# A change to a kernel

A Trainium2 kernel in raw Bass. Each change is traced through the code before it is run; then its result is given, and at the end why.

## The inputs

From the reference program:

~~~python
D_MODEL = 1024
BATCH = 1
SEQ = 256
DEPTH = 1
D_MIX = D_MODEL
GDN_HEADS = 4
GDN_HEAD_DIM = 128
GDN_WIDTH = GDN_HEADS * GDN_HEAD_DIM
CONV_WIDTH = 5
CHUNK = 64
SWA_HEADS = 8
SWA_HEAD_DIM = 64
SWA_WIDTH = SWA_HEADS * SWA_HEAD_DIM
DILATION_PATTERNS = ((128, 1), (512, 4), (2048, 16))
BAND_BLOCK = 64
REL_BUCKETS = 32
REL_MAX_DISTANCE = 1024
D_FF = 2816
EPS = 1e-6
NEG_BIG = -1e30
SPLITS = (3 * GDN_WIDTH, GDN_WIDTH, 2 * GDN_HEADS, 2 * GDN_HEADS, 3 * SWA_WIDTH)
N_IN = sum(SPLITS)
DEPTH_2 = 2
CTX_LEN = 256
GRID_W = 64
HALF = 0.5
N_ADA = 9
CONV_CH = 384
CONV_K = 31
N_HEADS = 8
Q_LORA = 384
KV_LORA = 256
QK_NOPE = 64
QK_ROPE = 32
V_DIM = 64
ROPE_AXIS = QK_ROPE // 2
ROPE_BASE = 10000.0
ATTN_SCALE = (QK_NOPE + QK_ROPE) ** -0.5
Q_BLOCK = 128
FOURIER_GROUPS = 4
FOURIER_GROUP_CH = 128
FOURIER_WIDTH = FOURIER_GROUPS * FOURIER_GROUP_CH
MIX_WIDTH = 2 * CONV_CH + Q_LORA + KV_LORA + QK_ROPE + FOURIER_WIDTH
N_BRANCH = 3
_drawn_inputs = setup_inputs
def setup_inputs(seed=0):
    out = dict(first_inputs(seed))
    for name, value in second_inputs(seed + 1).items():
        if name != "x":
            out[name + "_2"] = value
    return out
def setup_inputs(seed=0):
    import zlib
    import numpy as np
    out = dict(_drawn_inputs(seed))
    spreads = {}
    factors = {'ffn1_norm': 5.448,
     'mix_norm': 4.137,
     'gdn_norm_w': 6.761,
     'q_norm_w': 8.0,
     'k_norm_w': 8.0,
     'rel_bias': 3.091,
     'ffn2_norm': 7.583,
     'final_norm': 2.769,
     'ctx_2': 4.593,
     'g_ffn1_2': 8.0,
     'g_mix_2': 8.0,
     'b_dw_2': 33.544,
     'ln_g_conv_2': 44.355,
     'ln_b_conv_2': 47.88,
     'b_pw_conv_2': 31.231,
     'g_qnorm_2': 8.0,
     'w_uq_2': 2.726,
     'g_kvnorm_2': 8.0,
     'b_fourier_2': 34.124,
     'b_bgate_2': 23.101,
     'g_ffn2_2': 8.0,
     'g_final_2': 7.767}
    for name, (base, spread) in spreads.items():
        noise = np.random.default_rng([zlib.crc32(name.encode()), seed]).standard_normal(out[name].shape)
        drawn = base * np.exp(spread * noise) if base else spread * noise
        out[name] = jnp.asarray(drawn.astype(out[name].dtype))
    for name, factor in factors.items():
        out[name] = (out[name] * factor).astype(out[name].dtype)
    return out
~~~

## The kernel

This version passes the check below. Parts that the changes do not touch are left out, as marked.

~~~python
import math
from contextlib import ExitStack
from dataclasses import dataclass
import numpy as np
import concourse.bass as bass
from concourse import mybir
F32 = mybir.dt.float32
F32R = mybir.dt.float32r
ALU = mybir.AluOpType
ACT = mybir.ActivationFunctionType
AX = mybir.AxisListType.X
D, T, FF = 1024, 256, 2816
NF = FF // 128
EPS = 1e-6
UC = 1024
NR, NH, AHEAD = 4, 3, 2
# ... lines 17 to 25 left out
    at, out = 0, {}
# ... lines 27 to 77 left out
    def get(self):
        assert not all(self.held)
        while self.held[self.n % len(self.held)]:
            self.n += 1
        i = self.n % len(self.held)
        self.n += 1
        self.held[i] = True
        return Place(i, self.free[i])
# ... lines 86 to 90 left out
    def done(self, place, *events):
        self.free[place.i], self.held[place.i] = events, False
# ... lines 93 to 123 left out
        for _ in range(min(start, width - len(active))):
# ... lines 125 to 153 left out
def beside(main, *others):
    for _ in rounds((main, *others), 1 + len(others)):
        pass
class Plan:
    def __init__(self):
        self.steps, self.units, self.at = [], [], 0
        self.PS, self.TM, self.SM = Ring(8), Ring(7), Ring(8)
        self.SS, self.RB = Ring(1), Ring(2)
        self.view, self.lastU = "U0", None
# ... lines 163 to 167 left out
    def add(self, kind, **f):
        self.steps.append(Step(kind, **f))
    def weights(self, pieces):
        units, unit, n = [], [], 0
        for p in pieces:
            if n + p[3] > UC:
                units.append((n, unit))
                unit, n = [], 0
            unit.append((p, n))
            n += p[3]
        units.append((n, unit))
        out = []
        for n, unit in units:
            for i, (p, c) in enumerate(unit):
                out.append((len(self.units), c, p[3], i == len(unit) - 1))
            self.units.append((self.at, n, unit))
            self.at += 128 * n
        return tuple(out)
    def raw_only(self, u):
        return self.units[u][2][0][0][0][:3] == "adt"
    def with_splits(self):
        cut = [u for u in range(len(self.units)) if not self.raw_only(u)]
        place = {u: i for i, u in enumerate(cut)}
        steps, used, done, top, late = [], set(), 0, 0, []
        self.slot = {u: i % NH for u, i in place.items()}
        self.ring = {u: i % NR for u, i in place.items()}
        self.cut = cut
        self.rows = [u for u in range(len(self.units)) if self.raw_only(u)]
        self.over = {u: cut[i - NH] if i >= NH else None for u, i in place.items()}
        for s in self.steps:
            if s.kind == "fetch":
                turns = [s.u]
            elif s.kind == "ahead":
                turns = [top + 1]
            else:
                turns = sorted({wt[0] for wt in s.wts} & place.keys())
            for u in turns:
# ... lines 205 to 211 stand in the diff
            while late and (not late[0][0] or late[0][1] in turns and s.kind not in ("fetch", "ahead")):
                steps.append(Step("split_lo", u=late.pop(0)[1]))
            if s.kind not in ("fetch", "ahead"):
                steps.append(s)
                used |= {wt[0] for wt in s.wts if wt[3]}
# ... lines 217 to 219 left out
    def gemm(self, key, pieces, n, m=128, x=None, need=(), wts=None, b=None, **f):
        b = b or self.PS.get()
        self.add("gemm", key=key, wts=wts or self.weights(pieces), x=x or self.view, n=n, m=m, b=b, need=need, **f)
        if not x:
            self.lastU = ("mm", key)
        return b
    def fetch(self, pieces):
        wts = self.weights(pieces)
        self.add("fetch", u=wts[-1][0])
        return wts
    def pair(self, keys, wts, n, need):
        b, b2 = self.PS.get(), self.PS.get()
        self.add("pair", key=keys, wts=wts, x=self.view, n=n, b=b, b2=b2, need=need)
        self.lastU = ("mm", keys[1])
        self.add("ahead")
        return b, b2
    def begin(self, keys, pieces, order, need, first_st):
        wts, h = self.weights(pieces[0]), order[0]
        b, b2 = self.PS.get(), self.PS.get()
# ... lines 239 to 243 left out
        for _ in range(4):
            next(between, None)
        one = self.weights(pieces[1])
        b3 = self.gemm((keys[2], "first"), None, 256, wts=again(one), o=256 * h)
        for _ in between:
# ... lines 249 to 251 left out
        self.gemm(keys[2], None, 256, wts=one, b=b3, o=256 * h)
# ... lines 253 to 255 left out
        for m, wts in tiles:
# ... lines 257 to 260 left out
        for m, wts in tiles:
# ... lines 262 to 275 left out
        for _ in work:
# ... lines 277 to 282 left out
    def x_add(self, key, n, b, gate, o=0):
        self.add("x_add", key=key, n=n, o=o, b=b, arg=gate)
        self.PS.done(b, ("x_add", key))
    def ada(self, n, junk):
        for l, b in [next(self.adas) for _ in range(n)]:
            self.add("ada", key=(l, b), arg=(l, b) not in self.hold, wts=self.weights([(f"adt{l}", b, 0, 1024)]), need=junk[0].after + junk[1].after)
# ... lines 289 to 295 stand in the diff
            self.add("norm", key=(name, k), n=256, t=t, rb=rb, need=(wait_u,))
            if k:
                self.add("norm_lo", key=(name, k - 1), n=256, t=late)
                self.TM.done(late, ("ul", (name, k - 1)))
            late = t
            if k == 5:
# ... lines 302 to 308 stand in the diff
        for k in range(8):
            t = self.TM.get()
            self.add(kind, key=(name, k, h), n=256, o=256 * h, x=view, t=t, rb=rb, need=(wait_u,), arg=(l, i))
            if k:
                self.add("anorm_lo", key=(name, k - 1, h), n=256, o=256 * h, x=view, t=late, arg=(l, i))
                self.TM.done(late, ("ul", (name, k - 1, h)))
            late = t
            if k < 7:
                yield
        self.add("anorm_lo", key=(name, 7, h), n=256, o=256 * h, x=view, t=late, arg=(l, i))
        self.TM.done(late, ("ul", (name, 7, h)))
        yield
    def halves(self, name):
        return [tuple(("ul", (name, k, h)) for k in range(8)) for h in range(2)]
    def first_of(self, p):
        return [(p + x, k, 0, 128) for k in range(8) for x in "gu"]
# ... lines 325 to 341 stand in the diff
                self.ada(share(turns + 1) - share(turns), junk)
                turns += 1
        self.add("exp_table")
        stat = stat or Stat(self, p, n)
        for m in range(8 if n == 256 else 7):
            if m > 5 and beside:
                for _ in range(4):
                    next(beside)
# ... lines 350 to 355 stand in the diff
            self.TM.done(t, *([("ada_x", self.last_ada)] if self.last_ada else []))
# ... lines 357 to 383 stand in the diff
            yield from self.ada_half(*norm, 0, rb, "fnorm")
            for k in range(8):
                self.add("final1", key=k, rb=rb)
            self.RB.done(rb, ("final1", 7))
            self.RB.done(rc, ("nt", ("n10", 7, 1)))
        self.block2(self.begin_ffn("f10", (1, 0), self.halves("n10"), state))
    def block2(self, begun):
        olds = ("mm", ("f2", "d", 7))
        for l in range(2):
# ... lines 393 to 395 left out
            norm = (f"nm{l}", l, 1, self.lastU, "U0" if l else "U1")
# ... lines 397 to 400 left out
            norm = (f"n2{l}", l, 2, self.lastU, "U0" if l else "U1")
            self.view = norm[-1]
            if l:
# ... lines 404 to 408 left out
                keys = [(p, "g", 0), (p, "u", 0)]
                begun = dict(zip(keys, self.pair(keys, wts, n, self.halves(norm[0])[0])))
                olds = ("mm", (f"wout{l}", 7))
            else:
                wout = lambda m: [(f"wout{l}", k, 128 * m, 128) for k in range(8)]
                second = self.seam((f"wout{l}",), [(m, wout(m)) for m in (5, 6, 7)], f"Y{l}", (), (l, 1), stat, norm)
                begun = self.begin_ffn(p, (0, 1), self.halves(norm[0]), second)
                olds = ("mm", (f"wout{l}", 7, 1))
            stat = self.ffn(p, n, begun, (l, 2), (olds,))
            if not l:
                norm = ("n11", 1, 0, self.lastU, "U1")
                second = self.seam((p, "d"), [(7, self.down(p, 7))], p, (), (l, 2), stat, norm)
                begun = self.begin_ffn("f11", (0, 1), self.halves("n11"), second)
                olds = ("mm", (p, "d", 7, 1))
# ... lines 423 to 443 stand in the diff
        def conv_silu(g):
            while not set(range(4 * g, 4 * g + 4)) <= done:
                yield
            self.add("conv_silu", key=g)
            yield ("A", 1050),
            silued.add(g)
        def gate(h):
# ... lines 451 to 472 left out
        def decay():
            yield from PS.room(2)
            yield from TM.room()
            b, b2, t = PS.get(), PS.get(), TM.get()
# ... lines 477 to 503 left out
        def by_token(i, base, dst):
# ... lines 505 to 507 left out
            b = PS.get()
            self.add("tok_tr", key=(i, base), b=b)
            yield ("P", 1100),
            self.add("tok_out", key=(i, base), b=b, arg=dst, need=(old,))
            PS.done(b, ("tok_out", (i, base)))
            yield ("D", 680),
        def attn_qk(j):
            yield from PS.room(2)
            yield from TM.room(2)
            b = self.gemm(("qk", j), win(2064 + 128 * j), 256)
            t, t2 = TM.get(), TM.get()
            self.add("qk_sq", key=j, b=b, t=t)
            yield split + (("P", 2750), ("A", 400))
            yield from PS.room()
            b2 = PS.get()
            self.add("qk_sum", key=j, t=t, t2=t2, b=b2)
            TM.done(t, ("qk_mm", j))
            PS.done(b2, ("qk_ln", j))
            yield ("P", 430), ("A", 410), ("A", 410)
# ... lines 527 to 531 left out
        def attn_v():
            yield from PS.room(2)
            b, b2 = PS.get(), PS.get()
# ... lines 535 to 576 left out
        def band_out(c):
            while not {2 * c, 2 * c + 1} <= oh:
                yield
            yield from PS.room()
            b = PS.get()
# ... lines 582 to 588 stand in the diff
        first_o, roots = {}, []
        self.add("gain_root")
        self.add("neg", x="UO")
        def delta(order, d):
            i = order if d == 0 else 1 - order
# ... lines 594 to 671 left out
        for _ in rounds([*[delta(o, d) for o in range(2) for d in range(2)], gates(), context()], 6):
# ... lines 673 to 681 left out
        wout = lambda ms, ks: [("wout", k, 128 * m, 128) for m in ms for k in ks]
        banks, need = {}, tuple(("ol", k // 2) if k < 4 else ("bl", k - 4) for k in range(8))
# ... lines 684 to 696 left out
        stat = Stat(self, "wout", 256)
        for m in range(8):
            if m % 2 == 0:
                wts = self.weights(wout((m, m + 1), range(4)))
            b = self.gemm(("wout", m), None, 256, x="UO", need=need, wts=wts[m % 2 * 4:m % 2 * 4 + 4], b=banks[m], start=False,
                          lag=7)
# ... lines 703 to 708 stand in the diff
        PS, TM, SM = self.PS, self.TM, self.SM
        win = lambda c: [(f"win{l}", k, c, 128) for k in range(8)]
        self.add("mix2_load", key=l, n=n, need=(old,))
        QR, KR, PT, AR = Ring(3), Ring(3), Ring(2), Ring(3)
        keys = [("cg", l, 0), ("ca", l, 0), ("cg", l, 1)]
        pieces = [[(f"win{l}", k, c, 128) for k in range(8) for c in (384, 0)], win(512)]
        ctx = iter(())
        if l:
            wts, b, b2 = self.weights(pieces[0]), PS.get(), PS.get()
# ... lines 718 to 721 left out
            first = dict(zip(keys, (b, b2)))
        else:
            first = self.begin(keys, pieces, (0, 1), need, second)
# ... lines 725 to 783 left out
        prepared, todo, krt, begun, gated = {}, {}, set(), [], {}
        def attention():
# ... lines 786 to 850 left out
            def soft(h, s):
# ... lines 852 to 854 left out
                k0, nk = (0, 512) if s == 0 else (256, 256)
# ... lines 856 to 942 left out
        def branch(i, x, wname, nk, done, alone, some=2):
# ... lines 944 to 979 left out
        stat = Stat(self, f"wout{l}", n)
# ... lines 981 to 986 left out
class Stat:
    def __init__(self, plan, name, n, kind="sq"):
        self.p, self.name, self.n, self.i, self.late, self.kind = plan, name, n, 0, None, kind
        self.w = 512 if kind == "sq2" else n
        self.ss, self.halves, self.ended = plan.SS.get(), {}, 0
    def add_(self, src, k, *need):
        p = self.p
        if self.i == 0:
            p.add(self.kind, key=(self.name, 0), n=self.n, x=src, arg=k, t=None, rb=self.ss, need=need)
        else:
            self.settle()
            t = p.TM.get()
            p.add(self.kind, key=(self.name, self.i), n=self.n, x=src, arg=k, t=t, need=need)
            self.late = t
        self.i += 1
# ... lines 1002 to 1008 left out
    def half(self, h, src, m, need):
        p = self.p
        self.settle()
        last, late = self.halves.get(h, (("sq_add", (self.name, self.i - 1)), None))
# ... lines 1013 to 1017 left out
        t, key = p.TM.get(), (self.name, m, h)
# ... lines 1019 to 1030 left out
    def rsqrt_half(self, h, count, rb=None):
        p, name = self.p, (self.name, h)
        last, (key, t) = self.halves[h]
        b = self.ones(name, last, ("sq", key), 256, 256 * h, t)
        rb = rb or p.RB.get()
# ... lines 1036 to 1042 left out
    def rsqrt(self, count, ring=None, o=0):
        p = self.p
        ring = ring or p.RB
        b, rb = self.whole(), ring.get()
        p.add("root", key=self.name, n=self.n, o=o, b=b, rb=rb, arg=(count, "TM" if ring is p.TM else "RB"))
        p.PS.done(b, ("st_ln", self.name))
        return Norm(rb.i, rb.after, self.name)
    def rsqrt_final(self):
        p = self.p
        b, rb = self.whole(), p.RB.get()
# ... lines 1053 to 1055 left out
def again(wts):
    return tuple((u, c, m, False) for u, c, m, _ in wts)
@dataclass(frozen=True)
class Norm(Place):
    name: object
DELTA = {"delta_mm": ("dl_e1", "dl_e2", "dl_e3", "dl_e4", "dl_kkm", "dl_kqm", "dl_tr", "dl_wt0", "dl_y1", "dl_pm", "dl_wm", "dl_wtm",
# ... lines 1062 to 1068 stand in the diff
    def __init__(self):
        self.count, self.value, self.sem = {}, {}, {}
    def up(self, event, *keys, by=1):
        name = SHARED.get(event, event)
        self.count[name] = self.count.get(name, 0) + by
        for k in keys:
            self.value[event, k] = self.count[name]
        return self.sem.get(name), by
    def landed(self, event, *keys):
        return self.up(event, *keys, by=16)
    def at(self, event, key):
        return SHARED.get(event, event), self.value[event, key] if self.sem else 1
# ... lines 1081 to 1087 left out
    def wait_ge(self, name, value):
        if self.seen.get(name, 0) < value:
            self.seen[name] = value
            if self.S.sem:
                self.eng.wait_ge(self.S.sem[name], value)
    def each(self, events):
        for name, key in events:
            self.wait_ge(*self.S.at(name, key))
# ... lines 1096 to 1104 left out
def program(plan, nc, stack, wstream, cols, consts, consts2, bias, xin, cvec, out):
    S = Signals()
    up, at, landed = S.up, S.at, S.landed
    def sb(name, shape, dt=F32, st=None):
        return (st or stack).enter_context(nc.sbuf_tensor(name, shape, dt))
    X = sb("X", [128, 8, 512])
    U = sb("U", [128, 2 * 4096 + 64], F32R)
# ... lines 1112 to 1122 left out
    w_raw = sb("w_raw", [128, NR, UC])
# ... lines 1124 to 1127 left out
    HI = {f"U{i}": U[:, 48 - 48 * i:4144 - 48 * i].rearrange("p (k t) -> p k t", k=8) for i in range(2)}
    LO = {f"U{i}": U[:, 4144 - 48 * i:8240 - 48 * i].rearrange("p (k t) -> p k t", k=8) for i in range(2)}
# ... lines 1130 to 1138 left out
        HI[name], LO[name] = sb(name + "H", shape, F32R, st), sb(name + "L", shape, F32R, st)
    hidden("f1", 256)
    with ExitStack() as st:
# ... lines 1142 to 1148 left out
        with ExitStack() as s2:
            CV = sb("CV", [128, 12, 260], F32, s2)
            QB = sb("QB", [128, 8, 256], F32, s2)
            VB = sb("VB", [128, 2, 512], F32, s2)
            BW = sb("BW", [128, 8, 384], F32, s2)
            PT1 = sb("PT", [128, 3, 2, 256], F32, s2)
            OT1 = sb("OT1", [128, 2, 512], F32, s2)
# ... lines 1156 to 1161 stand in the diff
    for l in range(2):
        n = 512 if l == 0 else 256
        ns = n // 256
        if l:
            hidden("f11", 512)
# ... lines 1167 to 1202 left out
    def col(name, k=0, n=1):
        return PC[:, COL[name][0] + k:COL[name][0] + k + n]
# ... lines 1205 to 1207 left out
    def PS(b, n=512, m=128):
        return banks[b.i][0:m, 0:n]
    def TM(t, n=512, m=128):
        return tmp[0:m, t.i, 0:n]
    def RB(rb, n=512, m=128, o=0):
        return ssb[0:m, 1 + rb.i, o:o + n]
# ... lines 1214 to 1227 left out
    def delta(key):
        order, d = key
# ... lines 1230 to 1258 left out
    def used(u):
        return at("ada" if plan.raw_only(u) else "mm", ("unit", u))
    def source(u):
        start, n, _ = plan.units[u]
        return bass.AP(tensor=wstream.tensor, offset=start, ap=[[n, 128], [1, n]])
    def tensor(pe):
        w = Waits(pe, S)
        for s in plan.steps:
# ... lines 1267 to 1512 left out
            elif k == "soft":
                l, h, s_, i = s.key
                QK, qs = M2[l]["QK"], 256 * s_ + 128 * i
                k0, nk = (0, 512) if s_ == 0 else (256, 256)
# ... lines 1517 to 1529 left out
            elif k == "pv":
                l, h, s_ = s.key
                k0, nk = (0, 512) if s_ == 0 else (256, 256)
# ... lines 1533 to 1568 left out
    def scalar(act):
        w, table = Waits(act, S), None
        for s in plan.steps:
# ... lines 1572 to 1611 left out
            elif k == "root":
                o = TM(s.rb, s.n) if s.arg[1] == "TM" else RB(s.rb, s.n, o=s.o)
                w.wait_ge(*at("st", s.key))
                w.each(s.rb.after)
                act.activation(o, PS(s.b, s.n), ACT.Ln, scale=1.0 / s.arg[0], bias=EPS).then_inc(*up("st_ln", s.key))
                w.wait_ge(*at("st_ln", s.key))
                act.activation(o, o, ACT.Exp, scale=-0.5).then_inc(*up("st_exp", s.key))
            elif k == "neg":
                w.wait_ge(*at("c1", 0))
                w.wait_ge(*at("cn", 0))
                act.activation(neg(s), ident, ACT.Copy, scale=-1e30)
                act.activation(HI[s.x][:, 0:2, :], two(CN[:, 0:512]), ACT.Copy).then_inc(*up("neg", 0))
            elif k == "gain_root":
                v = MODT[:, 296:304]
                w.wait_ge(*at("cols", 0))
                act.activation(v, col("final_norm", 0, 8), ACT.Square).then_inc(*up("gain_a", 0))
# ... lines 1628 to 1630 left out
                act.activation(v, v, ACT.Exp, scale=0.5).then_inc(*up("gain_root", 0))
            elif k == "roots":
                r = [RB(s.rb, 256, o=o) for o in (0, 256)]
                w.wait_ge(*at("st", s.key))
                w.each(s.rb.after)
                act.activation(r[1], PS(s.b)[:, 256:512], ACT.Ln, scale=1.0 / D, bias=EPS * EPS).then_inc(*up("st_ln", s.key))
                w.wait_ge(*at("st_ln", s.key))
                act.activation(r[1], r[1], ACT.Exp, scale=-0.5).then_inc(*up("st_exp", s.key))
# ... lines 1639 to 1644 stand in the diff
                act.activation(HI[s.x][:, s.key[1], 0:s.n], TM(s.t, s.n), ACT.Copy).then_inc(*up("uh", s.key))
            elif k in ("anorm", "fnorm"):
                (l, i), (_, j, h) = s.arg, s.key
                w.wait_ge(*at("nt", s.key))
                w.each(s.need)
                act.activation(HI[s.x][:, j, s.o:s.o + 256], TM(s.t, 256), ACT.Identity,
# ... lines 1651 to 1668 stand in the diff
                               scale=col("conv_w", 5 * s.key)).then_inc(*up("tap0", s.key))
            elif k == "conv_silu":
                v = CQ[:, 4 * s.key:4 * s.key + 4, :]
                for j in range(4 * s.key, 4 * s.key + 4):
                    w.wait_ge(*at("tap", (j, 4)))
                act.activation(v, v, ACT.Silu).then_inc(*up("conv_silu", s.key))
            elif k == "gate_in":
                w.wait_ge(*at("mm", ("in", 12 + s.key)))
                w.each(s.need)
                act.activation(ZG[:, s.key, :], PS(s.b, 256), ACT.Copy).then_inc(*up("gate_in", s.key))
            elif k == "gate_silu":
                w.wait_ge(*at("gate_in", 3))
                act.activation(ZG[:], ZG[:], ACT.Silu).then_inc(*up("gate_silu", 0))
            elif k == "decay_tr":
                w.wait_ge(*at("mm", "decay"))
                w.each(s.t.after)
                act.activation(TM(s.t)[0:16, 0:256], PS(s.arg)[0:16, 0:256], ACT.Copy).then_inc(*up("decay_f", 0))
            elif k == "decay_exp":
# ... lines 1687 to 1689 left out
                act.activation(GAI[2], GAI[1], ACT.Exp, scale=-1.0).then_inc(*up("dec_e", 1))
# ... lines 1691 to 1695 left out
                act.activation(GAI[4], AB(s.b)[:, :, 8:16], ACT.Exp, scale=-1.0).then_inc(*up("dec_e", 3))
# ... lines 1697 to 1733 left out
            elif k == "band_o":
# ... lines 1735 to 1738 left out
                for i in range(2):
                    e = act.activation(OT1[:, i, 64 * h:64 * h + 64], PS(s.b)[:, 64 * i:64 * i + 64], ACT.Copy,
                                       scale=SM(s.sm, 6 + i, 7 + i))
# ... lines 1742 to 1805 left out
            elif k == "lat":
# ... lines 1807 to 1809 left out
                act.activation(HI[f"{x.upper()}{l}"][:, j, :], PS(s.b, s.n), ACT.Copy,
                               scale=col(f"{s.arg}{l}", j)).then_inc(*up("lat_hi", s.key))
# ... lines 1812 to 1838 left out
            elif k == "soft_o":
# ... lines 1840 to 1842 left out
                for i, sm in enumerate(s.arg):
                    w.wait_ge(*at("soft_r", (*s.key, i)))
                    e = act.activation(by_token(l, 2 * s_ + i)[:, 64 * h:64 * h + 64], PS(s.b)[:, 64 * i:64 * i + 64], ACT.Copy,
                                       scale=SM(sm, 3, 4))
# ... lines 1847 to 1860 left out
            elif k == "four_z":
                w.wait_ge(*at("mm", ("fz", *s.key)))
                w.each(s.t.after)
                act.activation(TM(s.t, s.n), PS(s.b, s.n), ACT.Copy).then_inc(*up("four_z", s.key))
            elif k == "four_o":
# ... lines 1866 to 1868 left out
                act.activation(HI[f"FO{l}"][:, j, :], PS(s.b, s.n), ACT.Copy).then_inc(*up("fo_hi", s.key))
            elif k == "bgate":
                l, m, i = s.key
                w.wait_ge(*at("mm", ("bg", l, m, i)))
                w.each(s.t.after)
                act.activation(TM(s.t, s.n), PS(s.b, s.n), ACT.Sigmoid,
                               bias=col(f"b_bg{l}", 8 * i + m)).then_inc(*up("bgate", s.key))
            elif k == "branch" and s.key[2] == 0:
                l, m, i = s.key
                w.wait_ge(*at("y_sum", (l, m)))
                act.activation(HI[f"Y{l}"][:, m, :], TM(s.t, s.n), ACT.Copy).then_inc(*up("yh", (l, m)))
    def vector(dve):
        w = Waits(dve, S)
        for s in plan.steps:
            k = s.kind
            if k == "ada":
                (l, b), u = s.key, s.wts[0][0]
                slot = plan.rows.index(u) % 2
                raw = w_ada[:, slot, :]
# ... lines 1888 to 1896 left out
            elif k == "split_lo":
                u, n = s.u, plan.units[s.u][1]
                w.wait_ge(*at("w_hi", u))
                dve.tensor_tensor(w_lo[:, plan.slot[u], 0:n], w_raw[:, plan.ring[u], 0:n],
                                  w_hi[:, plan.slot[u], 0:n].bitcast(F32), ALU.subtract).then_inc(*up("w_lo", u))
            elif k == "sq_add":
                o = ssb[:, 0, s.o:s.o + s.n]
# ... lines 1904 to 1909 stand in the diff
                w.each(s.t.after)
                dve.scalar_tensor_tensor(out=TM(s.t, s.n), in0=X[:, s.key[1], 0:s.n], scalar=col(s.key[0], s.key[1]),
                                         in1=RB(s.rb, s.n), op0=ALU.mult, op1=ALU.mult).then_inc(*up("nt", s.key))
            elif k == "norm_lo":
                w.wait_ge(*at("uh", s.key))
                dve.tensor_tensor(LO[s.x][:, s.key[1], 0:s.n], TM(s.t, s.n), HI[s.x][:, s.key[1], 0:s.n].bitcast(F32),
                                  ALU.subtract).then_inc(*up("ul", s.key))
            elif k in ("anorm", "fnorm"):
                (l, i), (_, j, h), c = s.arg, s.key, slice(s.o, s.o + 256)
                w.wait_ge(*at("st_exp", s.rb.name))
# ... lines 1920 to 1926 left out
                dve.scalar_tensor_tensor(out=TM(s.t, 256), in0=X[:, j, c], scalar=gain, in1=root, op0=ALU.mult,
                                         op1=ALU.mult).then_inc(*up("nt", s.key))
            elif k == "anorm_lo":
                (l, i), (_, j, h), c = s.arg, s.key, slice(s.o, s.o + 256)
                w.wait_ge(*at("uh", s.key))
                dve.scalar_tensor_tensor(
                    out=LO[s.x][:, j, c], in0=TM(s.t, 256), scalar=MOD[:, l, 24 * i + j, h:h + 1],
                    in1=HI[s.x][:, j, c].bitcast(F32), op0=ALU.add, op1=ALU.subtract).then_inc(*up("ul", s.key))
# ... lines 1935 to 1942 stand in the diff
            elif k == "x_add":
                w.wait_ge(*at("mm", s.key))
                m = s.key[1] if s.key[1] != "d" else s.key[2]
                if s.arg is None:
                    dve.scalar_tensor_tensor(out=X[:, m, 0:s.n], in0=PS(s.b, s.n), scalar=0.5, in1=X[:, m, 0:s.n],
                                             op0=ALU.mult, op1=ALU.add).then_inc(*up("x_add", s.key))
                else:
                    l, i = s.arg
                    for o in range(0, s.n, 256):
                        h, c = (s.o + o) // 256, slice(s.o + o, s.o + o + 256)
                        dve.scalar_tensor_tensor(
                            out=X[:, m, c], in0=PS(s.b)[:, c],
                            scalar=DER[:, l, 3 + i, m, h:h + 1], in1=X[:, m, c], op0=ALU.mult,
                            op1=ALU.add).then_inc(*up("x_add", s.key))
            elif k == "x_add1":
                m = s.key[1]
                w.wait_ge(*at("mm", s.key))
                dve.tensor_tensor(X[:, m, 0:256], X[:, m, 0:256], PS(s.b, 256), ALU.add).then_inc(*up("x_add", s.key))
            elif k == "derive":
# ... lines 1962 to 1965 left out
                w.wait_ge(*at("cols", 0))
# ... lines 1967 to 1974 left out
                if s.key == (0, 0):
                    w.wait_ge(*at("der", s.key))
                    dve.tensor_tensor(MODT[:, 288:296], DER[:, 0, 0, :, 0:1].rearrange("p k v -> p (k v)"),
                                      col("final_norm", 0, 8), ALU.mult).then_inc(*up("gains", 0))
# ... lines 1979 to 2107 left out
                    dve.tensor_copy(SD[d], PS(s.b)).then_inc(*up("dl_s", s.key))
# ... lines 2109 to 2111 left out
                        dve.tensor_copy(OS[:, :, ck], h4(PS(s.b))).then_inc(*up("dl_os", s.key))
                    else:
                        w.wait_ge(*at("dl_os", s.arg))
                        dve.tensor_tensor(OS[:, :, ck], OS[:, :, ck], h4(PS(s.b)), ALU.add).then_inc(*up("dl_os", s.key))
# ... lines 2116 to 2268 left out
    def gpsimd(pool):
        w = Waits(pool, S)
        for s in plan.steps:
            k = s.kind
            if k == "mix1_load":
                w.each(s.need)
                pool.memset(CV[:, :, 0:2], 0.0)
                pool.memset(CV[:, :, 258:260], 0.0).then_inc(*up("cv_pad", 1))
# ... lines 2277 to 2306 left out
            elif k == "mix2_load":
                l, VC = s.key, M2[s.key]["VC"]
                w.each(s.need)
                pool.memset(VC[:, :, :, 0:15], 0.0)
                pool.memset(VC[:, :, :, 271:286], 0.0).then_inc(*up("vc_pad", (l, 1)))
# ... lines 2312 to 2322 stand in the diff
        for i, u in enumerate(plan.rows[:2]):
            sp.dma_start(w_ada[:, i, :], source(u)).then_inc(*landed(f"a{i}", u))
        more, rows = plan.cut[NR:], plan.rows[2:]
        for s in plan.steps:
            if s.kind == "split_lo" and more:
                u = more.pop(0)
                w.wait_ge(*at("w_lo", s.u))
                sp.dma_start(w_raw[:, plan.ring[u], 0:plan.units[u][1]], source(u)).then_inc(*landed(f"w{plan.ring[u]}", u))
            elif s.kind == "ada" and s.arg and rows:
# ... lines 2332 to 2334 left out
                sp.dma_start(w_ada[:, i, :], source(u)).then_inc(*landed(f"a{i}", u))
            elif s.kind == "rows" and rows:
                w.each(s.need)
                for u in (rows.pop(0), rows.pop(0)):
                    i = plan.rows.index(u) % 2
                    sp.dma_start(w_ada[:, i, :], source(u)).then_inc(*landed(f"a{i}", u))
        for k in range(8):
            w.wait_ge(*at("final2", k))
            sp.dma_start(out[:, 256 * k:256 * k + 256], X[:, k, 0:256]).then_inc(*landed("out", k))
# ... lines 2344 to 2347 left out
    with nc.Block() as block:
        @block.sync
        def _(eng):
            sync(eng)
        @block.scalar
        def _(eng):
            scalar(eng)
        @block.vector
        def _(eng):
            vector(eng)
        @block.gpsimd
        def _(eng):
            gpsimd(eng)
        @block.tensor
        def _(eng):
            tensor(eng)
def host_arrays(inputs):
# ... lines 2365 to 2382 left out
    plan = Plan()
    units, total = plan.units, plan.at
    stream = np.empty(total, np.float32)
    for at, n, ps in units:
# ... lines 2387 to 2392 left out
    c1 = {"ffn1_norm": fm(a["ffn1_norm"][0]), "mix_norm": fm(a["mix_norm"][0]), "ffn2_norm": fm(a["ffn2_norm"][0]),
# ... lines 2394 to 2407 left out
    cols = np.empty((128, ncol), np.float32)
    for name, (at, n) in COL.items():
# ... lines 2410 to 2431 left out
~~~

## The check

Each version is built for the chip and then run in the instruction-level simulator with its race detector on. The run must end, and the outputs must be finite and agree with the reference within bounds. A version can fail by a data race, a semaphore race, a deadlock, NaN or inf, wrong values, a read of memory that it has not written, or a refusal by the build. The simulator fills memory that was never written with NaN and refuses most reads of bytes that still belong to an earlier tile. The race detector takes semaphore waits and drains, with what follows from them, as order. Queue order serves between TensorE's matmuls and transposes, except in the row-tile case below; on another engine it does not order a compute instruction's write after an earlier compute instruction's read, whatever the distance. It also counts as data races, when nothing orders them, two engines on one PSUM bank and 32-partition quadrant, reads included; two matmuls from different row tiles of one tiling mode into one bank and quadrant; and two Pool instructions in which different Q7 cores both read or both write the same 16 partitions, the cores being counted from each operand's start partition. A wait on an engine's compute instruction covers its earlier compute instructions. Most reads of SBUF or PSUM bytes last written under another tensor's name are refused, padding included.

## Change 1, to the kernel above

~~~diff
--- before.py
+++ after.py
@@ -205,7 +205,7 @@
                 used |= {wt[0] for wt in s.wts if wt[3] and wt[0] < u}
                 at = place[u] if u in place else place[top] + 1
                 top = max(top, u) if s.kind != "ahead" else top
-                while done < min(at + AHEAD + 1, len(cut)) and (done < NH or cut[done - NH] in used):
+                while done < min(at + (s.n if s.kind == "fetch" and s.n else AHEAD + 1), len(cut)) and (done < NH or cut[done - NH] in used):
                     steps.append(Step("split_hi", u=cut[done]))
                     late.append([s.lag, cut[done]])
                     done += 1
@@ -289,7 +289,18 @@
             self.last_ada = (l, b)
             if b % 24 == 23:
                 self.add("derive", key=(l, b // 24))
-    def norm_to_u(self, name, rb, wait_u):
+    def raw(self, name, view, k, *need):
+        self.add("raw", key=(name, k), x=view, need=need)
+    def raw_begin(self, name, view, keys, wts, stat):
+        need = tuple(("ul", ("raw", name, k)) for k in range(8))
+        b = [self.PS.get() for _ in range(4)]
+        f = dict(x=view, n=256, need=need)
+        self.add("pair", key=(), wts=wts[0][:8], b=b[0], b2=b[1], **f)
+        rb = stat.rsqrt(D)
+        self.add("pair", key=keys[:2], wts=wts[0][8:], k0=4, b=b[0], b2=b[1], **f)
+        self.add("pair", key=keys[2:], wts=wts[1], b=b[2], b2=b[3], **f)
+        return rb, dict(zip(keys, b))
+    def norm_to_u(self, name, rb, wait_u, *done):
         late = None
         for k in range(8):
             t = self.TM.get()
@@ -302,7 +313,7 @@
                 self.add("ahead")
         self.add("norm_lo", key=(name, 7), n=256, t=late)
         self.TM.done(late, ("ul", (name, 7)))
-        self.RB.done(rb, ("nt", (name, 7)))
+        self.RB.done(rb, ("nt", (name, 7)), *done)
         return tuple(("ul", (name, k)) for k in range(8))
     def ada_half(self, name, l, i, wait_u, view, h, rb, kind="anorm"):
         late = None
@@ -325,17 +336,20 @@
     def begin_ffn(self, p, order, need, first_st):
         return self.begin([(p, "g", 0), (p, "u", 0), (p, "g", 1)],
                           [self.first_of(p), [(p + "g", k, 128, 128) for k in range(8)]], order, need, first_st)
+    def second_of(self, p):
+        return [(p + x, k, 128, 128) for k in range(8) for x in "gu"]
     def down(self, p, m):
         return [(p + "d", k, 128 * m, 128) for k in range(NF)]
-    def ffn(self, p, n, begun, gate, old, stat=None, beside=None):
+    def ffn(self, p, n, begun, gate, old, stat=None, beside=None, raw=None, rb=None):
         turns, share = 0, lambda i: min(i * ADA[p] // ADAS[p], ADA[p])
         junk = self.TM.take(5, 6)
         for j in range(NF):
             g, u = (begun.get((p, x, j)) or self.gemm((p, x, j), [(p + x, k, 128 * j, 128) for k in range(8)], n)
                     for x in "gu")
             t = self.TM.get()
-            self.add("ffn_h", key=(p, j), n=n, b=g, b2=u, t=t, need=old)
-            self.PS.done(g, ("silu", (p, j)))
+            late = rb if j < 2 else None
+            self.add("ffn_h", key=(p, j), n=n, b=g, b2=u, t=t, need=old, rb=late)
+            self.PS.done(g, ("g_r" if late else "silu", (p, j)))
             self.PS.done(u, ("hm", (p, j)))
             self.TM.done(t, ("hl", (p, j)))
             if j:
@@ -350,6 +364,8 @@
             b = self.gemm((p, "d", m), self.down(p, m), n, x=p, need=tuple(("hl", (p, k)) for k in range(NF)))
             self.x_add((p, "d", m), n, b, gate)
             stat.add_("X", m, ("x_add", (p, "d", m)))
+            if raw:
+                self.raw(*raw, m, ("x_add", (p, "d", m)))
             self.ada(share(turns + 1) - share(turns), junk)
             turns += 1
         for t in junk:
@@ -357,27 +373,33 @@
         return stat
     def whole(self):
         self.add("load")
+        wts = [self.weights(self.first_of("f1")), self.weights(self.second_of("f1"))]
+        for k in range(4):
+            self.raw("ffn1_norm", "UO", k, ("x", 0))
+        self.add("fetch", u=wts[0][0][0], n=1)
+        for k in range(4, 8):
+            self.raw("ffn1_norm", "UO", k, ("x", 1))
+        self.add("fetch", u=wts[0][-1][0])
         stat = Stat(self, "x", 256)
         for k in range(8):
-            stat.add_("X", k, ("x", 0))
-        wts = self.fetch(self.first_of("f1"))
-        rb = stat.rsqrt(D)
-        need = self.norm_to_u("ffn1_norm", rb, None)
+            stat.add_("X", k, ("x", k // 4))
+        rb, begun = self.raw_begin("ffn1_norm", "UO", [("f1", x, j) for j in range(2) for x in "gu"], wts, stat)
+        self.norm_to_u("ffn1_norm", rb, None, ("hm", ("f1", 1)))
         self.add("cs")
-        keys = [("f1", "g", 0), ("f1", "u", 0)]
-        stat = self.ffn("f1", 256, dict(zip(keys, self.pair(keys, wts, 256, need))), None, ())
-        wts = self.fetch([("win", k, 128 * j, 128) for k in range(8) for j in range(2)])
-        rb = stat.rsqrt(D)
-        need = self.norm_to_u("mix_norm", rb, self.lastU)
-        rc, stat = self.mix1(wts, need)
-        wts = self.fetch(self.first_of("f2"))
-        rb = stat.rsqrt(D)
-        need = self.norm_to_u("ffn2_norm", rb, self.lastU)
-        keys = [("f2", "g", 0), ("f2", "u", 0)]
-        begun = dict(zip(keys, self.pair(keys, wts, 256, need)))
+        stat = self.ffn("f1", 256, begun, None, (), raw=("mix_norm", "UO"), rb=rb)
+        pieces = [[("win", k, 128 * (j + i), 128) for k in range(8) for i in range(2)] for j in (0, 2)]
+        wts = [self.weights(pieces[0]), self.weights(pieces[1])]
+        self.add("fetch", u=wts[0][-1][0])
+        rb, first = self.raw_begin("mix_norm", "UO", [("in", j) for j in range(4)], wts, stat)
+        self.norm_to_u("mix_norm", rb, self.lastU, ("conv_r", 3))
+        rc, stat = self.mix1(first, rb)
+        wts = [self.weights(self.first_of("f2")), self.weights(self.second_of("f2"))]
+        self.add("fetch", u=wts[0][-1][0])
+        rb, begun = self.raw_begin("ffn2_norm", "UR", [("f2", x, j) for j in range(2) for x in "gu"], wts, stat)
+        self.norm_to_u("ffn2_norm", rb, self.lastU, ("hm", ("f2", 1)))
         norm = ("n10", 0, 0, ("mm", ("f2", "u", NF - 1)), "U1")
         stat = Stat(self, "f2", 256, "sq2")
-        stat = self.ffn("f2", 256, begun, None, (("mm", ("wout", 7)),), stat, self.ada_half(*norm, 1, rc))
+        stat = self.ffn("f2", 256, begun, None, (("mm", ("wout", 7)),), stat, self.ada_half(*norm, 1, rc), rb=rb)
         self.view = "U1"
         def state():
             rb = stat.rsqrt_final()
@@ -423,21 +445,20 @@
         rb = stat.rsqrt(D)
         for k in range(8):
             self.add("final2", key=k, rb=rb)
-    def mix1(self, wts, need):
+    def mix1(self, first, rb):
         self.add("mix1_load", need=(("mm", ("f1", "d", 7)),))
         win = lambda c, m=128: [("win", k, c, m) for k in range(8)]
         PS, TM, SM = self.PS, self.TM, self.SM
         PT = Ring(3)
-        first = self.pair([("in", 0), ("in", 1)], wts, 256, need)
         done, silued, qk, kv, qn, vb = set(), set(), [], [], set(), []
         old, split, oh = ("mm", ("f1", "d", 7)), (("A", 1050), ("D", 1250)), set()
         def conv(j):
-            if j > 1:
+            if j > 3:
                 yield from PS.room()
-            b = first[j] if j < 2 else self.gemm(("in", j), win(128 * j), 256)
-            self.add("conv_in", key=j, b=b, need=(old,))
-            PS.done(b, ("conv_in", j))
-            yield split + (("P", 2750), ("A", 380))
+            b = first["in", j] if j < 4 else self.gemm(("in", j), win(128 * j), 256)
+            self.add("conv_in", key=j, b=b, need=(old,), rb=rb if j < 4 else None)
+            PS.done(b, ("conv_in" if j > 3 else "conv_r", j))
+            yield split + (("P", 2750), ("A", 380)) if j > 3 else (("D", 420),)
             self.add("conv_taps", key=j, need=(old,))
             yield ("A", 500), ("D", 1940)
             done.add(j)
@@ -582,7 +603,7 @@
             self.add("band_out", key=c, b=b, x="UO")
             PS.done(b, ("bl", c))
             yield ("P", 540), ("A", 300), ("D", 420)
-        order = "c0 c1 q0 q4 v b0 b1 o0 c2 c3 q1 q5 b2 b3 o1 c4 c5 c6 c7 s0 s1 q2 q6 b4 b5 o2 u0 u1 u2 u3 k0 k1 q3 q7 b6 b7 o3 c8 c9 c10 c11 s2 d w0 w1 g0 g1"
+        order = "c0 c1 c2 c3 q0 q4 v b0 b1 o0 q1 q5 b2 b3 o1 c4 c5 c6 c7 s0 s1 q2 q6 b4 b5 o2 u0 u1 u2 u3 k0 k1 q3 q7 b6 b7 o3 c8 c9 c10 c11 s2 d w0 w1 g0 g1"
         kinds = dict(c=conv, g=gate, q=attn_qk, b=band, o=band_out, s=conv_silu, u=unit, k=lambda i: by_token(i, 4, "K"),
                      w=lambda i: by_token(i, 8, "V"))
         paced([attn_v() if t == "v" else decay() if t == "d" else kinds[t[0]](int(t[1:])) for t in order.split()])
@@ -703,6 +724,7 @@
             self.add("x_add1", key=("wout", m), n=256, b=b)
             PS.done(b, ("x_add", ("wout", m)))
             stat.add_("X", m, ("x_add", ("wout", m)))
+            self.raw("ffn2_norm", "UR", m, ("x_add", ("wout", m)))
         return roots[0], stat
     def mix2(self, l, n, second, need, old):
         ns = n // 256
@@ -1062,7 +1084,7 @@
                       "dl_vnm", "dl_sm", "dl_o"),
          "delta_act": ("dl_x", "dl_y", "dl_cols", "dl_q", "dl_uu", "dl_w0", "dl_yy", "dl_p", "dl_wt", "dl_vn"),
          "delta_dve": ("dl_g", "dl_gq", "dl_t", "dl_it", "dl_i", "dl_p0", "dl_w", "dl_vb",
-                       "dl_s", "dl_os"),
+                       "dl_s", "dl_os", "conv_r", "g_r", "h_r"),
          "delta_pool": ("dl_ul", "dl_kb", "dl_kd")}
 SHARED = {event: sem for sem, events in DELTA.items() for event in events}
 class Signals:
@@ -1156,6 +1178,9 @@
             CB = sb("CB", [128, 128 + 768], F32, s2)
         GT_ = sb("GDN", [128, 4, 7, 512], F32, st)
     bd, mult, amask = CB[:, 0:128], CB[:, 128:512], CB[:, 512:896]
+    with ExitStack() as st:
+        sb("URgap", [128, 11616], F32, st)
+        HI["UR"], LO["UR"] = sb("URH", [128, 8, 256], F32R, st), sb("URL", [128, 8, 256], F32R, st)
     hidden("f2", 256)
     hidden("f10", 512)
     M2 = []
@@ -1639,6 +1664,11 @@
                 act.activation(r[0], PS(s.b)[:, 0:256], ACT.Ln, scale=1.0 / D, bias=EPS).then_inc(*up("st_l1", s.key))
                 w.wait_ge(*at("st_l1", s.key))
                 act.activation(r[0], r[0], ACT.Exp, scale=-0.5).then_inc(*up("st_r1", s.key))
+            elif k == "raw":
+                w.wait_ge(*at("cols", 0))
+                w.each(s.need)
+                act.activation(HI[s.x][:, s.key[1], 0:256], X[:, s.key[1], 0:256], ACT.Copy,
+                               scale=col(*s.key)).then_inc(*up("uh", ("raw", *s.key)))
             elif k == "norm":
                 w.wait_ge(*at("nt", s.key))
                 w.each(e for e in s.need if e)
@@ -1651,18 +1681,22 @@
                                bias=MOD[:, l, 24 * i + j, h:h + 1]).then_inc(*up("uh", s.key))
             elif k == "ffn_h":
                 p, j = s.key
-                w.wait_ge(*at("mm", (p, "g", j)))
-                w.each(s.t.after)
-                act.activation(TM(s.t, s.n), PS(s.b, s.n), ACT.Silu).then_inc(*up("silu", s.key))
+                if s.rb:
+                    w.wait_ge(*at("g_r", s.key))
+                    act.activation(TM(s.t, s.n), TM(s.t, s.n), ACT.Silu).then_inc(*up("silu", s.key))
+                else:
+                    w.wait_ge(*at("mm", (p, "g", j)))
+                    w.each(s.t.after)
+                    act.activation(TM(s.t, s.n), PS(s.b, s.n), ACT.Silu).then_inc(*up("silu", s.key))
                 w.wait_ge(*at("hm", s.key))
                 w.each(s.need)
                 act.activation(HI[p][:, j, :], TM(s.t, s.n), ACT.Copy).then_inc(*up("hh", s.key))
-            elif k == "conv_in":
+            elif k == "conv_in" and not s.rb:
                 w.wait_ge(*at("mm", ("in", s.key)))
                 w.each(s.need)
                 act.activation(CV[:, s.key, 2:258], PS(s.b, 256), ACT.Copy).then_inc(*up("conv_in", s.key))
             elif k == "conv_taps":
-                w.wait_ge(*at("conv_in", s.key))
+                w.wait_ge(*at("conv_in" if s.key > 3 else "conv_r", s.key))
                 w.wait_ge(*at("cv_pad", 1))
                 w.each(s.need)
                 act.activation(CQ[:, s.key, :], CV[:, s.key, 0:256], ACT.Copy,
@@ -1904,6 +1938,17 @@
                 w.wait_ge(*at("sq", s.key))
                 w.each(s.need)
                 dve.tensor_tensor(o, o, TM(s.t, s.n), ALU.add).then_inc(*up("sq_add", s.key))
+            elif k == "raw":
+                w.wait_ge(*at("uh", ("raw", *s.key)))
+                w.each(s.need)
+                dve.scalar_tensor_tensor(out=LO[s.x][:, s.key[1], 0:256], in0=X[:, s.key[1], 0:256], scalar=col(*s.key),
+                                         in1=HI[s.x][:, s.key[1], 0:256].bitcast(F32), op0=ALU.mult,
+                                         op1=ALU.subtract).then_inc(*up("ul", ("raw", *s.key)))
+            elif k == "conv_in" and s.rb:
+                w.wait_ge(*at("mm", ("in", s.key)))
+                w.wait_ge(*at("st_exp", s.rb.name))
+                w.each(s.need)
+                dve.tensor_tensor(CV[:, s.key, 2:258], PS(s.b, 256), RB(s.rb, 256), ALU.mult).then_inc(*up("conv_r", s.key))
             elif k == "norm":
                 w.wait_ge(*at("st_exp", s.rb.name))
                 w.wait_ge(*at("cols", 0))
@@ -1935,8 +1980,16 @@
             elif k == "ffn_h":
                 p, j = s.key
                 h = TM(s.t, s.n)
+                if s.rb:
+                    w.wait_ge(*at("mm", (p, "g", j)))
+                    w.wait_ge(*at("st_exp", s.rb.name))
+                    w.each(s.t.after)
+                    dve.tensor_tensor(h, PS(s.b, s.n), RB(s.rb, s.n), ALU.mult).then_inc(*up("g_r", s.key))
                 w.wait_ge(*at("silu", s.key))
                 w.wait_ge(*at("mm", (p, "u", j)))
+                if s.rb:
+                    dve.tensor_tensor(h, h, RB(s.rb, s.n), ALU.mult).then_inc(*up("h_r", s.key))
+                    w.wait_ge(*at("h_r", s.key))
                 dve.tensor_tensor(h, h, PS(s.b2, s.n), ALU.mult).then_inc(*up("hm", s.key))
                 w.wait_ge(*at("hh", s.key))
                 dve.tensor_tensor(LO[p][:, j, :], h, HI[p][:, j, :].bitcast(F32), ALU.subtract).then_inc(*up("hl", s.key))
@@ -2312,11 +2365,16 @@
     def sync(sp):
         w = Waits(sp, S)
         xs = xin.rearrange("p (c t) -> p c t", c=8)
-        sp.dma_start(X[:, :, 0:256], xs[:, :, 0:256]).then_inc(*landed("x", 0))
+        def weight_in(u):
+            sp.dma_start(w_raw[:, plan.ring[u], 0:plan.units[u][1]], source(u)).then_inc(*landed(f"w{plan.ring[u]}", u))
+        sp.dma_start(X[:, 0:4, 0:256], xs[:, 0:4, 0:256]).then_inc(*landed("x", 0))
         sp.dma_start(PC[:, 0:ncol], cols).then_inc(*landed("cols", 0))
+        weight_in(plan.cut[0])
+        sp.dma_start(X[:, 4:8, 0:256], xs[:, 4:8, 0:256]).then_inc(*landed("x", 1))
+        weight_in(plan.cut[1])
         sp.dma_start(C1[:], consts[:, 0:256]).then_inc(*landed("c1", 0))
-        for u in plan.cut[:NR]:
-            sp.dma_start(w_raw[:, plan.ring[u], 0:plan.units[u][1]], source(u)).then_inc(*landed(f"w{plan.ring[u]}", u))
+        for u in plan.cut[2:NR]:
+            weight_in(u)
         sp.dma_start(CS[:].rearrange("p v k -> p (v k)"), bass.AP(tensor=cvec.tensor, offset=0, ap=[[0, 128], [1, 2048]])).then_inc(
             *landed("cvec", 0))
         sp.dma_start(X[:, :, 256:512], xs[:, :, 256:512]).then_inc(*landed("x2", 0))
~~~

### Trace

1. Hunks in order.
- `with_splits`: a `fetch` step may carry its own look-ahead `s.n`.
- `raw`, `raw_begin`: new steps write HI/LO of `UO` or `UR`; three `pair` steps use four banks.
- `norm_to_u`: extra release events for `rb`.
- `ffn`: `ffn_h` takes `rb` for j<2, and the gate bank is released by `g_r`.
- `whole`: new prologue, waits on `("x", 0)` and `("x", 1)`.
- `mix1`: conv 0..3 come from four begun banks, and the order string moves c2, c3.
- `DELTA`: `conv_r`, `g_r`, `h_r` join the shared `delta_dve` semaphore.
- `program`: `UR` is placed behind `URgap` of 11616 floats.
- scalar and vector: handlers for `raw`, `conv_in`, `ffn_h`.
- `sync`: X arrives in two DMAs, both `landed("x", ...)`, with the weight loads reordered.

2. Split look-ahead. `wts[0]` is 16 pieces of 128, so 2048 columns, units 0 and 1. `fetch(u=0, n=1)`: at=0, bound min(1, len), so unit 0 is split. The second fetch has u=1: bound 4, but `done < NH or cut[done - NH] in used` stops at done=3. The pair on unit 0 then marks it used, if its last tuple has True: `wts[0][:8]` ends at piece 7, whose flag is `i == len(unit) - 1`, True. Unit 3 becomes eligible when a later step is visited. The slot arithmetic is unchanged, so this holds.

3. Are the sums right? `raw` gives HI = round(x·w) and LO = x·w − HI. The matmul gives W(x·w), and the per-token factor r is applied afterwards. For the gate, h = g·r, then Silu, then h·r, then ·u, which is silu(g·r)·(u·r). For conv, CV = PSUM·r for j<4. All three are algebraically right. In f2 and f1 only j = 0, 1 come from the begun banks, and `late = rb if j < 2` matches.

4. Operands of `ffn_h`. DVE `h, PS, RB` has one PSUM input and `h, h, RB` has none, so both are legal. Write to read on the same engine: `h_r` is incremented and then waited before `hm`. `g_r` reaches ACT by `w.wait_ge(*at("g_r", s.key))`, and DVE returns through the `silu` wait. The gate bank is read only by the `g_r` instruction, so the release event fits. The TM slot is guarded by `w.each(s.t.after)`, now on DVE.

5. Can the shared `delta_dve` count be met by another engine? All its events are incremented in the vector stream, and ScalarE/VectorE queues are strict FIFO, so counts rise in program order. `conv_r`, `g_r` and `h_r` are DVE only. No ambiguity arises there.

6. Release of `rb`. `norm_to_u` gives `("nt", (name, 7))` plus `("hm", (p, 1))` or `("conv_r", 3)`. The last reader of RB in f1 is `h_r` of j=1, before `hm` of j=1. In mix1, conv 3 is last in the moved order, c0 c1 c2 c3, so `conv_r` 3 covers the earlier ones. Both sit behind the `after` waits in `root`.

7. `UO` reuse. The mix pairs read UO; later `neg` writes `HI[s.x][:, 0:2, :]` with waits only on `c1` and `cn`. Is the write after the reads? ACT has by then waited on `("in", 4)` and later matmuls through `conv_in`, and a wait on an engine's compute instruction covers its earlier compute instructions. The raw writes for `mix_norm` come in the down projection, whose matmuls follow the f1 pairs; ACT has waited on `hm` for j=21, which follows those matmuls. UO's own address is in lines left out, so overlap with the f1 hidden buffers cannot be judged.

8. `UR` placement. The f2 hidden pair is 2·22·256·4 = 45056 bytes, and the gap is 46464 bytes, so UR lies past f2 if both start at the same base. It overlaps mix1 buffers. The writer waits on `x_add` of wout 0, whose matmul needed all `ol` and `bl` events, the end of the mixer chains. f10 overlaps UR and is written after `("mm", ("f2", "d", 7))`, later than the pairs that read UR. The printed lines show no open access.

9. Now the input DMAs. Before, one DMA used "x", the second half of X had its own name `x2`, and `cols`, `c1`, `cvec` each had theirs. Now:
`sp.dma_start(X[:, 0:4, 0:256], ...).then_inc(*landed("x", 0))` and
`sp.dma_start(X[:, 4:8, 0:256], ...).then_inc(*landed("x", 1))`.
`landed` calls `up(event, *keys, by=16)`, where `name = SHARED.get(event, event)` is "x" for both. `count["x"]` goes 16, then 32. So `at("x", 0)` = ("x", 16) and `at("x", 1)` = ("x", 32), one semaphore.

10. Is the second DMA issued only after the first has landed? Between them `sync` issues `cols` and `weight_in(plan.cut[0])`. `weight_in` is a bare `sp.dma_start` with no wait. No `w.wait_ge` stands anywhere in that prologue. Both X DMAs can be in flight together.

11. Who waits at 16? Steps `raw` k = 0..3 have need `("x", 0)`: ACT executes `w.wait_ge(*at("cols", 0))` then `w.each(s.need)`, that is x >= 16, and reads X[:, k]. With 16 increments from each DMA, the value 16, taken without the `cols` wait before it, can be made of, say, 10 from the first and 6 from the second. The Trainium skill's page on DMA: Bandwidth & Descriptors describes exactly this: two DMAs in flight on one semaphore let the earlier threshold pass before the earlier data has landed, and completion is not FIFO per issuing engine.

12. Does another wait close it? `cols` and w0 have their own semaphores; what ACT's full `cols` wait says of the first X DMA is left open here. The later wait of 32 is sound, since it needs both, but it comes after k = 0..3 have been read. The shared DMA names `w{ring}` and `a{i}` are reissued after a wait on consumption: `w.wait_ge(*at("w_lo", s.u))` for the weight ring. The prologue's `weight_in` calls hit distinct rings 0..3. In the prologue only "x" is doubled.

13. Weighing. The wait x >= 16, taken without the `cols` wait before it, may be met by increments of different DMAs, at the very first compute step. A data race on X[:, 0:4] would be the consequence of the same wait, so the semaphore race is named first. A smaller doubt is the unseen UO address and the `pair` handler with `k0`. The forecast is a semaphore race on "x".

Verdict before the run: it fails with a semaphore race (chance of passing: 22 in 100).

### Result

The version read memory that it had not written, or went out of bounds.

~~~text
RuntimeError: Attempt to read data for sbuf tensor U (id: 7) accessed memory that's uninitialized
~~~

## Trying a fix

The message names tensor U and no engine. U0 is the `view` of plain gemms. Formerly the first `pair` waited for `norm_to_u`'s eight `ul` events and covered later TensorE reads. `raw_begin` reads UO or UR and waits only for raw events, while `whole` drops the result of `norm_to_u`. So the gemm of j = 2 can read U0 before `norm` writes it; the mixer and f2 have the same gap. TensorE needs that wait after the begun pairs, ahead of every consumer. A wait at each `norm_lo` serves gemms and the left-out readers alike. Separately, step 10 holds: two flying DMAs share "x". The first X DMA can share `cols` instead, since its readers wait for 32, both transfers, leaving "x" to the second.

~~~diff
--- before.py
+++ after.py
@@ -376,5 +376,5 @@
         wts = [self.weights(self.first_of("f1")), self.weights(self.second_of("f1"))]
         for k in range(4):
-            self.raw("ffn1_norm", "UO", k, ("x", 0))
+            self.raw("ffn1_norm", "UO", k, ("cols", 0))
         self.add("fetch", u=wts[0][0][0], n=1)
         for k in range(4, 8):
@@ -383,5 +383,5 @@
         stat = Stat(self, "x", 256)
         for k in range(8):
-            stat.add_("X", k, ("x", k // 4))
+            stat.add_("X", k, ("x", 1) if k > 3 else ("cols", 0))
         rb, begun = self.raw_begin("ffn1_norm", "UO", [("f1", x, j) for j in range(2) for x in "gu"], wts, stat)
         self.norm_to_u("ffn1_norm", rb, None, ("hm", ("f1", 1)))
@@ -1290,4 +1290,6 @@
         w = Waits(pe, S)
         for s in plan.steps:
+            if s.kind == "norm_lo":
+                w.wait_ge(*at("ul", s.key))
             k = s.kind
             if k in ("gemm", "vproj", "decay_mm"):
@@ -2368,5 +2370,5 @@
         def weight_in(u):
             sp.dma_start(w_raw[:, plan.ring[u], 0:plan.units[u][1]], source(u)).then_inc(*landed(f"w{plan.ring[u]}", u))
-        sp.dma_start(X[:, 0:4, 0:256], xs[:, 0:4, 0:256]).then_inc(*landed("x", 0))
+        sp.dma_start(X[:, 0:4, 0:256], xs[:, 0:4, 0:256]).then_inc(*landed("cols"))
         sp.dma_start(PC[:, 0:ncol], cols).then_inc(*landed("cols", 0))
         weight_in(plan.cut[0])
~~~

The begun pairs precede `norm_lo` in the plan, so TensorE runs them first and then waits for U0; the norm depends on no later matmul, so no deadlock is expected. Every `cols` wait becomes 32 and counts both transfers; no semaphore or space is added. What remains is a second fault that the first hid, likely in the unseen placement of UO or UR beside live buffers, or a left-out use of `("x", 0)`. Chance of passing: 69 in 100.

The patched version passed the check.

The run confirms the patched version as a whole (it was not run on a chip); neither repair was tested alone, so the "x" repair is not proven separately. The patch cures the fault: TensorE waits for `ul` at every `norm_lo`, in the FFNs and the mixer. TensorE work placed after these steps gives up any overlap with the norm. The begun pairs keep theirs, and X still arrives in two DMAs. The doubts about the placement of `UO` and `UR` were guesses at left-out lines.

## Why change 1 failed

The deciding rule is in the Trainium skill's page "Trainium Architecture — The Big Picture": engines run in parallel and synchronize only through semaphores. Before the change, `self.pair(keys, wts, 256, need)` carried that wait, and TensorE's program order extended it to later readers. On a chip the matmul could take whatever `U` holds, so the harm is real; the later `mix_norm` and `ffn2_norm` uses would risk stale data (not run).

The trace in hindsight. Step 3 is true but stops short: "only j = 0, 1 come from the begun banks" was used to check the scaling, and j=2 was never followed to its operand and its `need`. Step 1 recorded only "extra release events" for `norm_to_u`, although the hunk in `whole` visibly drops its return value. Comparing the removed `self.pair(keys, wts, 256, need)` with `def gemm(..., x=None, need=(), ...)` would have shown the lost wait.

Step 6 checked only when `rb` is released, and step 7 only the reuse of `UO`; neither asked who waits for `U0`.

Steps 9 to 12 describe two DMAs in flight on one semaphore, which this run did not report. In the patched version the first half of X and the columns share `cols`, whose waits count both transfers. Step 13 ranked the "x" race first without having looked at the `U0` reads, so the verdict was right that the version fails but wrong about the kind of failure.

To carry over. When a change gives the first consumer of a buffer a different source, list the events that consumer waited for and find the next reader on the same engine that relied on them. A producer's returned event list that is newly discarded is one sign of such a place.
